# A change to a kernel

A Trainium2 kernel in raw Bass for eight cores. Each change is traced through the code before it is run; then its result is given, and at the end why.

## The inputs

From the reference program:

~~~python
D_MODEL = 1024
BATCH = 1
SEQ = 512
DEPTH = 2
D_MIX = D_MODEL
GLA_HEADS = 4
GLA_DK = 64
GLA_DV = 128
GLA_WIDTH = GLA_HEADS * GLA_DV
GLA_KEY_WIDTH = GLA_HEADS * GLA_DK
GLA_GATE_RANK = 16
GLA_GATE_TEMP = 16.0
GLA_CHUNK = 64
MLA_HEADS = 4
MLA_NOPE = 128
MLA_ROPE = 64
MLA_QK = MLA_NOPE + MLA_ROPE
MLA_DV = 128
MLA_WIDTH = MLA_HEADS * MLA_DV
MLA_Q_RANK = 256
MLA_KV_RANK = 128
ROPE_THETA = 10000.0
Q_BLOCK = 128
EPS = 1e-6
IN_SPLITS = (GLA_KEY_WIDTH, GLA_KEY_WIDTH, GLA_WIDTH, GLA_GATE_RANK, GLA_WIDTH,
             MLA_Q_RANK, MLA_KV_RANK, MLA_ROPE, MLA_WIDTH)
D_IN = sum(IN_SPLITS)
DEPTH_2 = 1
HEAD_DIM = 64
DIL_GROUPS = ((128, 1), (512, 4), (2048, 16))
N_GROUPS = 3
HEADS_PER_GROUP = 4
N_ATTN_HEADS = N_GROUPS * HEADS_PER_GROUP
ATTN_W = N_ATTN_HEADS * HEAD_DIM
ATTN_OUT_W = HEADS_PER_GROUP * HEAD_DIM
BLK = 128
SGU_CHUNK = 128
SGU_GROUPS = 4
SGU_W = 512
SGU_GROUP_W = SGU_W // SGU_GROUPS
N_BRANCH = 2
MEM_LEN = 256
MEM_HEADS = 4
def setup_inputs(seed=0):
    out = dict(first_inputs(seed))
    for name, value in second_inputs(seed + 1).items():
        if name != "x":
            out[name + "_2"] = value
    return out
def setup_inputs(seed=0):
    import zlib
    import numpy as np
    out = dict(_drawn_inputs(seed))
    spreads = {}
    factors = {'b_gla_gate': 8.0,
     'gla_norm_g': 4.099,
     'mla_q_norm_g': 8.0,
     'mla_kv_norm_g': 8.0,
     'q_head_g': 8.0,
     'k_head_g': 8.0,
     'g_mix_2': 6.139,
     'b_gate_2': 3.853,
     'g_sgu_2': 8.0,
     'g_cross_2': 8.0,
     'g_mem_2': 8.0,
     'g_ffn_2': 11.857}
    for name, (base, spread) in spreads.items():
        noise = np.random.default_rng([zlib.crc32(name.encode()), seed]).standard_normal(out[name].shape)
        drawn = base * np.exp(spread * noise) if base else spread * noise
        out[name] = __import__('jax').numpy.asarray(drawn.astype(out[name].dtype))
    for name, factor in factors.items():
        out[name] = (out[name] * factor).astype(out[name].dtype)
    return out
~~~

## The kernel

This version passes the check below. Parts that the changes do not touch are left out, as marked.

~~~python
from contextlib import ExitStack
import numpy as np
import concourse.bass as bass
from concourse import mybir
ALU = mybir.AluOpType
ACT = mybir.ActivationFunctionType
F32 = mybir.dt.float32
F32R = mybir.dt.float32r
I32 = mybir.dt.int32
U32 = mybir.dt.uint32
AX_X = mybir.AxisListType.X
N_CORES = 8
P = 128
S = 512
D = 1024
T = S // P
DK = D // P
# ... lines 18 to 37 left out
DIRECT = ('q2', 'u', 'g', 'bs', 'ba', 'wo2', 'qc', 'oc', 'gu', 'dn')
# ... lines 39 to 42 left out
KEPT = 3 * P
# ... lines 44 to 47 left out
FFN = FF // FFW
FOLDS = 3
HRING = 6
RRING = 3
MORE_SLOTS = 4
LATE_SLOTS = 6
LAST_SLOTS = 8
TEMP_SLOTS = 3
FFN_SLOTS = 4
OLD_SLOTS = 2
EARLY_SLOTS = 4
RING_SLOTS = 12
OWN_RING = 4
UNIT = 1024
# ... lines 62 to 67 stand in the diff
GAINS = [("q_head_g", "q_head_g", 1), ("k_head_g", "k_head_g", 1), ("norm_g", "norm", DK), ("mla_q_norm_g", "mq", 2),
         ("mla_kv_norm_g", "mkv", 1), ("gla_norm_g", "gla", 1), ("b_gla_gate", "bg", 2), ("g_mix_2", "mix", DK),
         ("b_gate_2", "bgate", 16), ("g_sgu_2", "sgu", 4), ("g_cross_2", "cross", DK), ("g_mem_2", "mem", DK),
         ("g_ffn_2", "ffn", DK)]
LAYERED = 7
def alibi_slopes():
    def pow2(n):
        start = 2.0 ** (-8.0 / n)
        return [start ** (i + 1) for i in range(n)]
    s = pow2(8) + pow2(16)[0::2][:4]
    return np.array(sorted(s, reverse=True), np.float32).reshape(3, 4)
SEMAPHORES = [
    "act_exp", "act_sq", "alpha_exp", "alpha_in", "angles", "attn_bias", "c_copied", "c_hi", "c_norm",
# ... lines 81 to 89 left out
    "v_copied", "vm_copied", "vmem_copied", "w_hi", "w_split", "w_split_dve", "w_used", "ws_masked",
    "wst_copied", "x", "x_half", "x_hi", "x_rs", "x_split", "x_squares", "xn", "xn_act", "y_hi", "y_split", "ya", "yc", ] + [f"w_raw{slot}" for slot in range(RRING + MORE_SLOTS + LATE_SLOTS + LAST_SLOTS + TEMP_SLOTS + OLD_SLOTS + FFN_SLOTS + RING_SLOTS - T) if
     slot != RRING + MORE_SLOTS + LATE_SLOTS + LAST_SLOTS + TEMP_SLOTS + OLD_SLOTS + 1]
def weight_units():
    units, blocks = [], {}
    def stream(key, pieces, row0, k_tiles, n, per=2):
        ids = []
        for k0 in range(0, k_tiles, per):
            kk = min(per, k_tiles - k0)
            ids.append((len(units), kk))
            units.append((kk, n, [(name, l, row0 + k0 * P, col, width) for name, l, col, width in pieces]))
        blocks[key] = ids
    for l in range(DEPTH):
# ... lines 103 to 111 left out
        for part_, r in (("wog", 0), ("wom", 512)):
            for b in range(2):
                stream((part_, l, b), [("w_out", l, b * 512, 512)], r, 4, 512)
# ... lines 115 to 133 left out
    for part_ in range(1, 3):
        stream(("vc", part_), values, (part_ + 1) * D // 4, DK // 4, 512)
    for b in range(2):
        stream(("oc", b), [("w_o_cross_2", 0, b * 512, 512)], 0, 4, 512)
    def ffn_in(i):
        stream(("gu", i), [("w_gate_up_2", 0, g * FF + i * FFW, FFW) for g in range(2)], 0, DK, 512)
    def ffn_out(i, halves=range(2)):
        for b in halves:
            stream(("dn", i, b), [("w_down_2", 0, b * 512, 512)], i * FFW, 2, 512)
    ffn_in(0)
    ffn_in(1)
    for i in range(2, FFN):
        ffn_in(i)
        ffn_out(i - 2)
    for b in range(2):
        ffn_out(FFN - 2, [b])
        ffn_out(FFN - 1, [b])
# ... lines 151 to 157 stand in the diff
        self.marks[key] = (sem, self.value[sem])
        return self.marks[key]
class Engine:
    def __init__(self, counts, sems, engine):
        self.counts, self.sems, self.engine = counts, sems, engine
        self.seen, self.last = {}, (None, 0)
    def wait_ge(self, sem, value):
        if value > self.seen.get(id(sem), 0):
            self.engine.wait_ge(sem, value)
            self.seen[id(sem)] = value
    def mark(self, sem, *key, frees=None, by=1):
        name, value = self.counts.add(sem, (sem,) + key, by)
        self.last = (self.sems[name], value)
        if frees is not None:
            self.counts.readers.setdefault(frees, []).append(self.counts.marks[(sem,) + key])
        return by
    def raises(self, key, frees=None):
        return self.sems[key[0]], self.mark(*key, frees=frees)
def program(nc, ctx, known, a, out):
    c = Counts(known)
    sems = {name: ctx.enter_context(nc.semaphore(name)) for name in SEMAPHORES}
    def done(*key):
        if known is None:
            return None, 0
        name, value = known.marks[key]
        return sems[name], value
    def at(*key):
        return done(*key)[1]
    def sb(name, shape, dt=F32):
        return ctx.enter_context(nc.sbuf_tensor(name, shape, dt))
    ident = sb("ident", [P, P])
    fold = sb("fold", [P, OWN])
    with ExitStack() as here:
        w_rings = here.enter_context(nc.sbuf_tensor("w_rings", [P, 2 * HRING, UNIT], F32))
    w_hi = sb("w_hi", [P, HRING, UNIT], F32R)
    w_lo = sb("w_lo", [P, HRING, UNIT], F32R)
    w_raw = sb("w_raw", [P, RRING, UNIT])
# ... lines 195 to 207 left out
    def kb(v):
        return int(v * KB)
    FIRST_AT, X_AT, A_AT = kb(-58), kb(-48), kb(-32)
    def place(name, shape, at, dt=F32):
        with ExitStack() as here:
            if at > FIRST_AT:
                here.enter_context(nc.sbuf_tensor(name + "_pad", [P, (at - FIRST_AT) // 4], F32))
            return here.enter_context(nc.sbuf_tensor(name, shape, dt))
# ... lines 216 to 266 left out
    u_t = place("u_t", [P, 4, OWN], kb(41.5))
    stage = place("stage", [P, AW // 2], kb(42.5))
    folded = place("folded", [P, FOLDS, 256], kb(46.5))
    ident_rs = place("ident_rs", [P, P], kb(50))
    sv = place("sv", [P, SGW], kb(50.5))
    w_st = place("w_st", [P, 4, OWN], kb(52.5))
    sg_b = place("sg_b", [P, 4, OWN], kb(15))
    mixed = place("mixed", [P, 4, OWN], kb(54.5))
    run_hl = place("run_hl", [P, 2, DK, P], kb(0), F32R)
    gate = place("gate", [P, 16, OWN], kb(57.5))
    part = place("part", [P, 8, OWN], kb(61.5))
    mix_own = place("mix_own", [P, DK, OWN], kb(65))
    pct = place("pct", [P, 4, P], kb(65))
# ... lines 280 to 286 stand in the diff
    sv_sq = place("sv_sq", [P, SGW], kb(13))
    km_t = place("km_t", [P, 4, MEM], 0)
    v_mem = place("v_mem", [P, 2, 512], kb(4))
    qc_t = place("qc_t", [P, 4, OWN], kb(8))
    pc = place("pc", [P, 2, MEM], kb(9))
    ya = place("ya", [P, 2, OWN], kb(11))
    pad_keys = place("pad_keys", [P, 2, KEYS], kb(53))
    dist_work = place("dist_work", [P, 3, KEYS], kb(57))
    mem_sq = place("mem_sq", [P, D], kb(46.5))
    mem = place("mem", [P, 2, D], X_AT + kb(4))
    g_fin = place("g_fin", [P, D], X_AT + kb(4))
    f_silu = place("f_silu", [P, 2, OWN], X_AT + kb(8))
    f_prod = place("f_prod", [P, 3, 2, OWN], X_AT + kb(8.5))
    w_more = place("w_more", [P, MORE_SLOTS, UNIT], kb(73))
    w_temp = place("w_temp", [P, TEMP_SLOTS, UNIT], kb(53))
    w_late = place("w_late", [P, LATE_SLOTS, UNIT], kb(16))
    w_early = place("w_early", [P, EARLY_SLOTS, UNIT], kb(45))
    a_raw = place("a_raw", [P, LAST_SLOTS, UNIT], A_AT)
# ... lines 305 to 312 left out
    def tile_columns(t):
        half_, odd = divmod(t, 2)
        return slice(half_ * 2 * P + odd, (half_ + 1) * 2 * P, 2)
# ... lines 316 to 319 left out
    def half_columns(ap, l, half_):
        if l == 0:
            return ap[:, half_ * 2 * P:(half_ + 1) * 2 * P]
        return ap.rearrange("p (g c) -> p g c", c=4)[:, :, 2 * half_:2 * half_ + 2]
# ... lines 324 to 336 left out
        to, six = dst.rearrange("p (t i q) -> p t i q", t=T, q=2), by_six(src).rearrange("p i j -> p j i")
# ... lines 338 to 347 left out
    def run_columns(part_):
        return part_[:, :, P:KEPT].rearrange("p k (q i) -> p k q i", q=2)[:, :, :, OWN:P].bitcast(F32)
    units, blocks = weight_units()
    n_units = len(units)
    direct = {u for key, ids in blocks.items() if key[0] in DIRECT for u, _ in ids}
    split_units = [u for u in range(n_units) if u not in direct]
    turn_of = {u: i for i, u in enumerate(split_units)}
    first_split = turn_of[blocks[("k2p",)][0][0]]
    def ring_row(u):
        n = turn_of[u]
        return n % HRING if n < first_split else (first_split + (n - first_split) % OWN_RING) % HRING
    def ring_before(u):
        n = turn_of[u]
        if n >= first_split + OWN_RING:
            return split_units[n - OWN_RING]
        return split_units[n - HRING] if n >= HRING else None
    def unit_view(ring, u, kk, n):
        return ring[:, ring_row(u), 0:kk * n].rearrange("p (k n) -> p k n", k=kk)
    slots, slot_sem = [], []
    for ring_, n_ in ((w_raw, RRING), (w_more, MORE_SLOTS), (w_late, LATE_SLOTS), (a_raw, LAST_SLOTS),
                      (w_temp, TEMP_SLOTS), (w_old, OLD_SLOTS)):
        slots += [ring_[:, s, :] for s in range(n_)]
    slots += [ring_[:, :] for ring_ in w_ffn] + [w_first[:, :]]
    slot_sem = list(range(len(slots) - 1))
    slots += [w_early[:, s, :] for s in range(EARLY_SLOTS)]
    MORE, LATE = RRING, RRING + MORE_SLOTS
    LAST = LATE + LATE_SLOTS
    TEMP = LAST + LAST_SLOTS
    OLD = TEMP + TEMP_SLOTS
    IN_FFN = OLD + OLD_SLOTS
    FIRST = IN_FFN + FFN_SLOTS
    EARLY = FIRST + 1
    slot_sem.append(IN_FFN)
    slot_sem += [LAST + s for s in range(EARLY_SLOTS)]
    slot_sem[IN_FFN + 1] = TEMP + 1
    IN_RINGS = EARLY + EARLY_SLOTS
    rows = [(first_split + i) % HRING for i in range(OWN_RING, HRING)]
    rows += [s for s in range(HRING) if s not in rows]
# ... lines 386 to 391 stand in the diff
    scored = ("psum_ready", "s", 1, MH - 1, T - 1)
    joins = {0: [(s, None, n_units) for s in range(RRING)]
             + [(EARLY + s, None, RRING + EARLY_SLOTS - 1) for s in range(EARLY_SLOTS)]}
    for u_, *joining in (
            (first_own - 22, FIRST, ("psum_ready", "hT", ("norm", 1), 1, DK // 2 - 1), last_of("wo2", 1)),
            (first_own - 3, OLD, ("gla_intra", 1, 1, 1), n_units),
            (first_own + 15, IN_FFN + 2, ("psum_ready", "pv", 1, MH - 1), n_units),
            (first_own + 16, OLD + 1, ("exps", 1, MH - 1, T - 1), n_units),
            (first_own - 4, MORE + 1, ("psum_ready", "go", 1, 1, 1), n_units),
            (first_own + 2, LATE + 1, ("psum_ready", "krT", 1, 1), last_of("v2p")),
            (first_own + 3, TEMP, ("psum_ready", "knT", 1, MH - 1), last_of("u")),
            (first_own + 4, MORE + 3, ("q_roped", 1), n_units),
            (first_own + 6, LATE + 3, scored, last_of("q2")),
            (first_own + 7, LATE + 0, scored, n_units),
            (first_own + 8, MORE + 0, scored, n_units),
            (first_own + 9, LATE + 2, scored, last_of("v2p")),
            (first_own + 10, LATE + 4, scored, last_of("v2p")),
            (first_own + 11, TEMP + 1, scored, last_of("g", 1)),
            (first_own + 12, TEMP + 2, scored, last_of("g", 3)),
            (first_own + 13, LATE + 5, ("psum_ready", "pT", 1, MH - 1, T - 1), last_of("g", 1)),
            (first_own + 14, MORE + 2, ("y_split", 1, GH + MH - 1), n_units)):
        joins[u_] = [tuple(joining)]
    joins[blocks[("kc",)][0][0] + 8] = [(LATE + s, ("psum_ready", "dv"), n_units) for s in range(1, LATE_SLOTS)]
    half_ = LAST_SLOTS // 2
    joins[first_own + JOIN_S] = [(LAST + s, ("psum_ready", "v2n", 2), n_units) for s in range(half_)]
    first_ffn = blocks[("gu", 0)][0][0]
    joins[first_ffn + JOIN_C] = [(s, ("psum_ready", "vc", 2, 1), n_units) for s in
                                 [LAST + half_ + s_ for s_ in range(half_)] + [IN_RINGS + s_ for s_ in range(2 * (HRING - OWN_RING), RING_SLOTS)]]
    for u_, *joining in (
            (first_ffn + JOIN_A, TEMP, ("psum_ready", "bs", 1), n_units),
            (first_ffn + JOIN_A + 1, TEMP + 2, ("psum_ready", "wo2", 1), n_units),
            (first_ffn + JOIN_B, IN_FFN, ("psum_ready", "cs"), n_units),
            (first_ffn + JOIN_B + 1, IN_FFN + 3, ("psum_ready", "cpT"), n_units),
            (first_ffn + JOIN_B + 2, IN_FFN + 1, ("psum_ready", "cpv"), n_units)):
        joins[u_] = joins.get(u_, []) + [tuple(joining)]
# ... lines 427 to 438 stand in the diff
        kk, n, _ = units[u]
        return slots[slot_of[u]][:, 0:kk * n]
    by_vector = {u for l in range(DEPTH) for key in (("mg", l), ("wog", l, 0), ("wog", l, 1))
                 for u, _ in blocks[key][2 if key[0] == "mg" else 0:]}
    on_dve = [u >= first_own or u in by_vector for u in range(n_units)]
    added = ([("u",)] + [("g", b) for b in range(4)] + [("bs", b) for b in range(2)]
             + [("ba", b) for b in range(2)] + [("qc",)] + [("gu", i) for i in range(FFN)])
    def folded_of(key):
        return folded[:, added.index(key) % FOLDS, :]
    def feature_tiles(ps, n=2):
        return ps.rearrange("p (f r i) -> p r f i", f=n, r=2)
    def by_two(ap):
        return ap.rearrange("p (r f) i -> p r f i", r=2)
    row, n_rows = {}, 0
    for i, (_, name, n) in enumerate(GAINS):
# ... lines 454 to 463 left out
    norms = [("norm", 0), ("norm", 1), "mix"]
    def bank(key):
        b = (known.bank if known else c.bank).get(key, 0)
# ... lines 467 to 469 left out
    def _(engine):
        pe = Engine(c, sems, engine)
        holder, count, done_units, ring = [None] * 8, [0], [0], list(range(8))
        def take(key):
            b = ring[count[0] % len(ring)]
            count[0] += 1
            if holder[b] is not None:
                for reader in (known.readers[holder[b]] if known else []):
# ... lines 478 to 486 left out
        def transposes(key, pieces, dst_n=P):
            ps = take(key)
            for j, (src, off) in enumerate(pieces):
# ... lines 490 to 492 left out
        def product(key, mode, outs, n, hi, lo, x_key=None, sel=token_tile, cols=slice(0, S), k0=0,
# ... lines 494 to 496 left out
            total = sum(kk for _, kk in blocks[key])
            k = 0
            for u, kk in blocks[key]:
                pe.wait_ge(*done("w_split", u))
                wh, wl = (unit_view(r, u, kk, n) for r in (w_hi, w_lo))
                for j in range(kk):
                    if x_key is not None:
                        pe.wait_ge(*done(*x_key, k0 + k))
                    for m in outs:
# ... lines 506 to 521 left out
                        for i, (lhs, rhs) in enumerate(pairs):
# ... lines 523 to 530 left out
                if k < total:
                    done_units[0] += 1
                    ins.then_inc(sems["w_used"], pe.mark("w_used"))
                c.marks[("w_used", u)] = c.marks[("w_used",) if k < total else ("psum_ready",) + key + (outs[-1],)]
# ... lines 535 to 537 left out
        def product_by_token(keys, tiles, hi, lo, x_key=None, k0=0, last=T - 1):
            for t in tiles:
                for key in keys:
                    ps = take(key + (t,))
                    total = sum(kk for _, kk in blocks[key])
                    k = 0
                    for u, kk in blocks[key]:
                        pe.wait_ge(*done("w_split", u))
                        wh, wl = (unit_view(r, u, kk, 512) for r in (w_hi, w_lo))
                        for j in range(kk):
                            if x_key is not None:
                                pe.wait_ge(*done(*x_key, k0 + k))
# ... lines 550 to 554 left out
                        if t == last:
                            done_units[0] += 1
                            if k < total:
                                ins.then_inc(sems["w_used"], pe.mark("w_used"))
                                c.marks[("w_used", u)] = c.marks[("w_used",)]
                    ins.then_inc(sems["psum_ready"], ready(key + (t,)))
                    if t == last:
                        c.marks[("w_used", u)] = c.marks[("psum_ready",) + key + (t,)]
        def mix_transposes(part_, t):
            per = 2 if part_ == "a" else 4
            for k in range(DK):
                if t == T - 1 and k == 0:
                    pe.wait_ge(sems["xn"], at("xn", "mix", t))
                if k == (0 if t < T - 1 else DK // 2):
                    pe.wait_ge(sems["xn_act"], at("xn_act", "mix", t))
                if len(turned[part_]) <= k // per:
                    turned[part_].append(take(("hT", "mix", part_, k // per)))
                at_ = (k % per) * (KEPT - P if part_ == "a" else P) + (P if t == T - 1 else 0)
                ins = nc.tensor.transpose(turned[part_][k // per][:, at_:at_ + P], xn[:, t, k * P:(k + 1) * P], ident[:, :])
                if t > 1 and k % per == per - 1:
                    ins.then_inc(sems["psum_ready"], ready(("hT", "mix", part_, k // per)))
        turned = {"a": [], "b": []}
        def half_transposes(l, half_):
            nm, banks = ("norm", l), []
            for t in (2 * half_, 2 * half_ + 1):
                for k in range(DK):
# ... lines 581 to 585 left out
                    if len(banks) <= k // 2:
                        banks.append(take(("hT", nm, half_, k // 2)))
                    to = banks[k // 2][:, (k % 2) * 2 * P:(k % 2 + 1) * 2 * P]
                    ins = nc.tensor.transpose(tile_in_half(to, t, l), xn[:, t, k * P:(k + 1) * P], ident[:, :])
                    if t % 2 == 1 and k % 2 == 1:
                        ins.then_inc(sems["psum_ready"], ready(("hT", nm, half_, k // 2)))
        def product_by_halves(key, l, n, hi, lo, sel, turned_behind):
            for half_ in range(2):
                banks, k = {}, 0
                for i, (u, kk) in enumerate(blocks[key]):
                    pe.wait_ge(*done("w_split", u))
                    wh, wl = (unit_view(r, u, kk, n) for r in (w_hi, w_lo))
                    for j in range(kk):
                        pe.wait_ge(*done("x_split", ("norm", l), half_, k))
                        for m in (2 * half_, 2 * half_ + 1):
# ... lines 601 to 612 left out
                    if half_ == 1:
                        if k < DK:
                            done_units[0] += 1
                            ins.then_inc(sems["w_used"], pe.mark("w_used"))
                        c.marks[("w_used", u)] = c.marks[("w_used",) if k < DK else ("psum_ready",) + key + (T - 1,)]
                    if half_ == 0 and i == turned_behind:
# ... lines 619 to 622 left out
        for l in range(DEPTH):
# ... lines 624 to 659 left out
            def gla_update(tp):
                for cc in range(2):
                    ps = take(("gu", l, tp, cc))
                    rows_ = slice(64 * cc, 64 * cc + 64)
                    for tt in range(2):
                        t = 2 * tp + tt
                        if 2 * t + cc == NCH - 1:
                            continue
# ... lines 668 to 673 left out
            def gla_out(tp):
# ... lines 675 to 688 left out
                def from_states():
                    for tt in range(2):
                        for cc in range(2):
                            ch = 4 * tp + 2 * tt + cc
                            if ch == 0:
                                continue
# ... lines 695 to 759 left out
            def mla_turn(h):
                for i in range(t0, T):
                    pe.wait_ge(*done("probs", l, h, i))
# ... lines 763 to 765 left out
            def mla_out(h):
# ... lines 767 to 771 left out
                for j in range(T):
                    pe.wait_ge(*done("probs_t", l, h, j))
# ... lines 774 to 795 left out
        def own_product(key, lhs, wait, n=512, ps=None, first=True, final=True):
            if ps is None:
                ps = take(key)
            total = sum(kk for _, kk in blocks[key])
            k = 0
            for u, kk in blocks[key]:
                pe.wait_ge(*done("w_raw", u))
                raw = raw_view(u).rearrange("p (k n) -> p k n", k=kk)
                for j in range(kk):
                    pe.wait_ge(*done(*wait(k)))
# ... lines 806 to 811 left out
                if k < total:
                    ins.then_inc(sems["w_used"], pe.mark("w_used"))
# ... lines 814 to 816 left out
        def turn(key, by=ident):
            ps = take(("T",) + key)
            pe.wait_ge(*done("folded", key))
# ... lines 820 to 830 left out
        def own_transposes(nm, b):
            ps = take(("hT", nm, b))
            pe.wait_ge(sems["own_x"], at("own_x", nm, b))
            for k in range(DK // 2):
                at_ = (b * DK // 2 + k) * P
                ins = nc.tensor.transpose(ps[:, k * OWN:(k + 1) * OWN], x[OWN_ROWS, T - 1, at_:at_ + P],
                                          ident[OWN_ROWS, OWN_ROWS])
            ins.then_inc(sems["psum_ready"], ready(("hT", nm, b)))
# ... lines 839 to 869 left out
        for b in range(4):
# ... lines 871 to 873 left out
            if b == 1:
# ... lines 875 to 880 left out
                ins.then_inc(sems["psum_ready"], ready(("mix",)))
# ... lines 882 to 895 left out
        for g in range(3):
            pe.wait_ge(*done("pt2", g))
# ... lines 898 to 979 left out
    def _(engine):
        act = Engine(c, sems, engine)
        rounded, look_ahead = [0], [LOOK]
        def round_until(n):
            while rounded[0] < min(n, n_units):
# ... lines 985 to 988 left out
                kk, n_, _ = units[u]
                act.wait_ge(*done("w_raw", u))
                if ring_before(u) is not None:
                    act.wait_ge(*done("w_used", ring_before(u)))
# ... lines 993 to 1005 left out
        def square_half(nm, t):
            act.wait_ge(*done("x_half", nm))
            nc.scalar.activation(xn[:, t, 0:D // 2], x[:, t, 0:D // 2], ACT.Square,
                accum_out=st[:, HALF:HALF + 1]).then_inc(sems["half_squares"], act.mark("half_squares", nm))
        def square_tile(nm, t, begin=0):
            act.wait_ge(*done("x", nm, t))
            nc.scalar.activation(xn[:, t, begin:D], x[:, t, begin:D], ACT.Square,
                accum_out=st[:, SS + t:SS + t + 1]).then_inc(sems["x_squares"], act.mark("x_squares", nm, t))
        def norm_squares(nm, tiles):
            round_until(first_units[1] + 1)
            for t in tiles:
                if t == T - 1:
                    square_half(nm, t)
                if t == tiles[0]:
                    act.wait_ge(*done("xn_free", nm))
                square_tile(nm, t, D // 2 if t == T - 1 else 0)
                scale_tile(nm, t)
        def round_mix(part_):
            per, cols = (2, slice(0, KEYS)) if part_ == "a" else (4, slice(KEYS, KEPT))
            n_tok = cols.stop - cols.start
            for k in range(DK):
                ps = bank_of("hT", "mix", part_, k // per, look=-1)
                nc.scalar.activation(a_hi[:, k, cols], ps[:, k % per * n_tok:(k % per + 1) * n_tok], ACT.Copy,
                    scale=gain("mix", k)).then_inc(sems["x_hi"], act.mark("x_hi", "mix", part_, k))
        def round_half(l, half_, ks, look=-1):
            nm = ("norm", l)
            for k in ks:
# ... lines 1033 to 1035 left out
                nc.scalar.activation(half_columns(a_hi[:, k, :], l, half_), half_of_bank(ps, k, l), ACT.Copy,
                    scale=gain(nm, k)).then_inc(sems["x_hi"], act.mark("x_hi", nm, half_, k))
        for l in range(DEPTH):
# ... lines 1039 to 1149 left out
            for b in range(2):
                for t in range(t0, T):
                    ps = bank_of("uq", l, b, t)
                    for hh in range(2):
                        col = QS + 8 * b + 2 * t + hh
                        if (l, b, t) > (0, 0, 1):
                            act.wait_ge(sems["act_sq"], c.value["act_sq"] - 3)
# ... lines 1157 to 1245 left out
        act.wait_ge(*done("xn_free", "mix"))
        square_tile("mix", 1)
        scale_tile("mix", 1)
        square_half("mix", 3)
        square_tile("mix", 3, D // 2)
        scale_tile("mix", 3)
        round_until(mix_units[3] + 1)
        round_mix("a")
        square_tile("mix", 2)
        scale_tile("mix", 2)
# ... lines 1256 to 1351 left out
        def copy_halves(i, look):
            ps = bank_of("gu", i, look=look)
            act.wait_ge(sems["psum_ready"], at("psum_ready", "T", *added[added.index(("gu", i)) - FOLDS]))
# ... lines 1355 to 1358 left out
        for i in range(FFN):
            look = 2 if i >= FFN - 2 else HRING - 1
# ... lines 1361 to 1369 left out
        for b in range(2):
            half_ = slice(b * D // 2, (b + 1) * D // 2)
# ... lines 1372 to 1379 left out
    def _(engine):
# ... lines 1381 to 1384 left out
        def split_low(u):
            kk, n_, _ = units[u]
            dve.wait_ge(sems["w_hi"], at("w_hi", u))
            if ring_before(u) is not None:
                dve.wait_ge(*done("w_used", ring_before(u)))
# ... lines 1390 to 1397 left out
        def lo_past(key, look=None):
# ... lines 1399 to 1404 left out
        def rsqrt(n, scale, sig, first=0, ss=SS, to=RS, rest=-0.5 * EPS, part_=slice(0, P)):
# ... lines 1406 to 1408 left out
            v.tensor_scalar(w, st[part_, ss + first:ss + first + n], -0.5 * scale, rest, ALU.mult,
                ALU.add).then_inc(sems["dve_step"], dve.mark("dve_step"))
# ... lines 1411 to 1414 left out
            v.tensor_scalar(rs.bitcast(I32), rs.bitcast(I32), -1.0, float(0x5f3759df + 2 ** 30 - 2 ** 22), ALU.mult,
                ALU.add).then_inc(sems["dve_step"], dve.mark("dve_step"))
# ... lines 1417 to 1438 left out
        def norm_tile(nm, t):
            rest = -0.5 * EPS
            if t == T - 1 and nm != norms[0]:
                rest = st[:, HALF + 1:HALF + 2]
                dve.wait_ge(sems["half_squares"], at("half_squares", nm))
                v.tensor_scalar(rest, st[:, HALF:HALF + 1], -0.5 / D, -0.5 * EPS, ALU.mult,
                    ALU.add).then_inc(sems["dve_step"], dve.mark("dve_step"))
# ... lines 1446 to 1457 left out
        def split_half(l, half_, ks, look=None):
            nm = ("norm", l)
            for k in ks:
                ps = bank_of("hT", nm, half_, k // 2, look=-1)
                dve.wait_ge(sems["x_hi"], at("x_hi", nm, half_, k | 1))
# ... lines 1463 to 1465 left out
        def split_mix(part_):
            per, cols = (2, slice(0, KEYS)) if part_ == "a" else (4, slice(KEYS, KEPT))
            n_tok = cols.stop - cols.start
            for k in range(DK):
                ps = bank_of("hT", "mix", part_, k // per, look=-1)
                dve.wait_ge(sems["x_hi"], at("x_hi", "mix", part_, k - k % per + per - 1))
# ... lines 1472 to 1474 left out
        def residual(key, b, tiles):
            for t in tiles:
                ps = bank_of(*key, b, t, look=2)
                v.tensor_tensor(x[:, t, b * 512:(b + 1) * 512], x[:, t, b * 512:(b + 1) * 512], ps,
                    ALU.add).then_inc(sems["dve_step"], dve.mark("dve_step", frees=key + (b, t)))
        def residual_tile(key, halves, nm, t, first=0):
            if t == first:
                dve.wait_ge(*dve.last)
            for b in halves:
                ps = bank_of(*key, b, t, look=2)
                name = ("x", nm, t) if b == 1 else ("x_half", nm) if t == T - 1 else STEP
                v.tensor_tensor(x[:, t, b * 512:(b + 1) * 512], x[:, t, b * 512:(b + 1) * 512], ps,
                    ALU.add).then_inc(*dve.raises(name, frees=key + (b, t)))
# ... lines 1488 to 1516 left out
        def angles():
# ... lines 1518 to 1539 left out
            for w, shift in ((0, 0.0), (1, 0.25)):
                sc = sincos[:, w].rearrange("p t d -> p (t d)")
                dve.wait_ge(*dve.last)
                v.tensor_scalar(turns, ang, 1.0 / two_pi, shift, ALU.mult, ALU.add).then_inc(sems["dve_step"],
                    dve.mark("dve_step"))
                dve.wait_ge(*dve.last)
                v.tensor_scalar(turns, turns, magic, None, ALU.add).then_inc(sems["dve_step"], dve.mark("dve_step"))
# ... lines 1547 to 1551 left out
                for piece in parts:
                    dve.wait_ge(*dve.last)
                    v.scalar_tensor_tensor(out=sc, in0=turns, scalar=-piece, in1=sc, op0=ALU.mult,
                        op1=ALU.add).then_inc(sems["dve_step"], dve.mark("dve_step"))
                dve.wait_ge(*dve.last)
                v.tensor_scalar(sc, sc, shift * two_pi, None, ALU.add).then_inc(sems["dve_step"],
# ... lines 1558 to 1563 left out
        for l in range(DEPTH):
# ... lines 1565 to 1598 left out
            dve.wait_ge(sems["psum_ready"], at("psum_ready", "hT", nm, 1, DK // 2 - 1))
# ... lines 1600 to 1603 left out
            v.tensor_reduce(st[:, SS:SS + 4], csq[:, :, 0:256], AX_X, ALU.add).then_inc(sems["dve_step"],
                dve.mark("dve_step"))
            dve.wait_ge(*dve.last)
            v.tensor_reduce(st[:, SS + 4:SS + 8], csq[:, :, 256:384], AX_X, ALU.add).then_inc(sems["dve_step"],
                dve.mark("dve_step"))
            dve.wait_ge(*dve.last)
            v.tensor_reduce(st[:, KPS:KPS + 4], csq[:, :, 384:C_W], AX_X, ALU.add).then_inc(sems["dve_step"],
# ... lines 1611 to 1626 left out
            def rotate(out_ap, src, nh, sig, angle0=0, tiles=T, halves=()):
# ... lines 1628 to 1644 left out
                v.tensor_tensor(out_ap[:, :, :, half:ROPE], ra, rb, ALU.add).then_inc(*dve.raises(sig))
# ... lines 1646 to 1653 left out
            for m in range(2):
                ps = bank_of("logit", l, m)
                dve.wait_ge(*dve.last)
                v.tensor_scalar(z_t[:, m, :], ps, gain(("bg", l), m), None, ALU.add).then_inc(sems["dve_step"],
# ... lines 1658 to 1661 left out
            for m in range(2):
# ... lines 1663 to 1669 left out
                v.tensor_tensor_scan(b_t[:, m, :], scan_keep[:, :], z_t[:, m, :], 0.0, ALU.mult,
                    ALU.add).then_inc(sems["cumulated"], dve.mark("cumulated", l))
# ... lines 1672 to 1704 left out
            for ch in range(NCH - 1):
                tp, tt, cc = ch // 4, (ch // 2) % 2, ch % 2
                ps = bank_of("gu", l, tp, cc)
                for m in range(2):
# ... lines 1709 to 1715 left out
                    else:
                        dve.wait_ge(*dve.last)
                        v.scalar_tensor_tensor(out=states[:, ch + 1, m, :], in0=states[:, ch, m, :],
                            scalar=e_b[:, m, ch * GCH + GCH - 1:ch * GCH + GCH], in1=upd, op0=ALU.mult,
                            op1=ALU.add).then_inc(sems["gla_state"], dve.mark("gla_state", l, ch + 1, frees=fr))
            intra_keep(1)
            for i in range(4):
# ... lines 1723 to 1726 left out
                v.tensor_reduce(st[:, GLA_SS:GLA_SS + 16].rearrange('p (t m q) -> p t m q', t=T, m=2)[:,
                    2 * tp:2 * tp + 2, :, par], buf.rearrange('p (t m d) -> p t m d', t=2, m=2), AX_X,
                    ALU.add).then_inc(sems["og_squares"], dve.mark("og_squares", l, i))
# ... lines 1730 to 1737 left out
            v.tensor_reduce(st[:, SS:SS + 16], k_sq[:, :, :, :].rearrange("p b h d -> p (b h) d"), AX_X,
                ALU.add).then_inc(sems["dve_step"], dve.mark("dve_step"))
            ssk = st[:, SS:SS + 16].rearrange("p (b t h) -> p b t h", b=2, t=T)
            dve.wait_ge(*dve.last)
            v.tensor_tensor(ssk, ssk, st[:, KPS:KPS + 4].unsqueeze(1).unsqueeze(3).to_broadcast([P, 2, T, 2]),
                ALU.add).then_inc(sems["dve_step"], dve.mark("dve_step"))
# ... lines 1744 to 1754 left out
            lo_until(blocks[("mg", l)][-1][0] + 1)
# ... lines 1756 to 1760 left out
            lo_until(blocks[("wog", l, 1)][1][0])
# ... lines 1762 to 1783 left out
            lo_until(blocks[("wog", l, 1)][1][0] + 1)
            residual(("wog", l), 0, range(t0, T))
            def maxima(h):
                for i in range(t0, T):
                    ps = bank_of("s", l, h, i, look=2 if h == 0 else None)
# ... lines 1789 to 1792 left out
                    v.tensor_tensor_reduce(out=ps[:, 0:n], in0=ps[:, 0:n], in1=unseen(l, i),
                        scale=-QK ** (-0.5), scalar=-NEG, op0=ALU.add, op1=ALU.min,
# ... lines 1795 to 1811 left out
            for h in range(MH):
                if h + 1 < MH:
                    maxima(h + 1)
                for j in (1, 3):
# ... lines 1816 to 1820 left out
                    c.marks[("probs_t", l, h, j)] = c.marks[("probs_tv", l, h, j)]
# ... lines 1822 to 1841 left out
            lo_until(blocks[("wom", l, 1)][-1][0] + 3)
            nxt = ("norm", l + 1) if l + 1 < DEPTH else "mix"
            c.marks[("xn_free", nxt)] = c.marks[("mla_y", l, MH - 1)]
        def own_rsqrt(nm):
            dve.wait_ge(sems["own_squares"], at("own_squares", nm))
            rsqrt(1, 1.0 / D, ("own_rs", nm), ss=OWN_SS, to=OWN_RS, part_=OWN_ROWS)
        def own_residual(key, b, nm):
            ps = bank_of(*key, b)
            dve.wait_ge(*dve.last)
            for r in range(2):
                quarter = x[OWN_ROWS, T - 1, b * 512 + r * 256:b * 512 + (r + 1) * 256]
                v.tensor_tensor(quarter, quarter, ps[HALVES[r], 0:256], ALU.add).then_inc(sems["own_x"],
                    dve.mark("own_x", nm, b, frees=key + (b,)))
        def own_split(nm, b):
            ps = bank_of("hT", nm, b)
            own = slice(b * DK // 2, (b + 1) * DK // 2)
            dve.wait_ge(*dve.last)
            v.tensor_tensor(own_g[:, own, :], own_tiles(ps, DK // 2), gains_of(nm, DK // 2, b * DK // 2),
                ALU.mult).then_inc(sems["own_gained"], dve.mark("own_gained", nm, b, frees=("hT", nm, b)))
# ... lines 1861 to 1876 left out
        def copy_halves(key, look=None):
            ps = bank_of(*key, look=look)
            before = added.index(key) - FOLDS
# ... lines 1880 to 1882 left out
        for t in OUT_ORDER[1][:-1]:
            residual_tile(("wom", DEPTH - 1), (0, 1), "mix", t, first=1)
            norm_tile("mix", t)
        lo_until(blocks[("k2p",)][1][0] + 1)
        residual_tile(("wom", DEPTH - 1), (0,), "mix", 2)
        lo_until(blocks[("k2p",)][3][0] + 1)
        residual_tile(("wom", DEPTH - 1), (1,), "mix", 2)
        split_mix("a")
        norm_tile("mix", 2)
        dve.wait_ge(*dve.last)
        own_columns = slice(2 * P - OWN, 2 * P)
        v.tensor_tensor(mix_own[:, :, :], a_hi[:, :, own_columns].bitcast(F32), a_lo[:, :, own_columns].bitcast(F32),
            ALU.add).then_inc(sems["mix_split"], dve.mark("mix_split"))
# ... lines 1896 to 1904 left out
        for t in range(2):
            lo_past(("q2",))
            dve.wait_ge(*dve.last)
            v.tensor_tensor_reduce(out=mem_sq[:, :], in0=mem[:, t, :], in1=mem[:, t, :], scale=1.0,
                scalar=0.0, op0=ALU.mult, op1=ALU.add, accum_out=st[:,
# ... lines 1910 to 1915 left out
        for g in (1, 2, 0):
            ps = bank_of("ds", g)
            for pr in range(2):
                tile = 2 * g + pr
                dve.wait_ge(*dve.last)
                v.scalar_tensor_tensor(out=p2[:, tile, :], in0=dist[:, g, :], scalar=st[:, SLOPE + tile:SLOPE + tile + 1],
                    in1=ps[:, pr * KEYS:(pr + 1) * KEYS], op0=ALU.mult, op1=ALU.add).then_inc(sems["attn_bias"],
# ... lines 1923 to 1927 left out
        lo_past(("v2n", 2), HRING)
# ... lines 1929 to 1932 left out
        step(v.tensor_tensor, lse, lse, mx, ALU.add)
# ... lines 1934 to 1939 left out
        step(v.tensor_tensor, all_, al[:, 0:2], al[:, 2:4], ALU.add)
        step(v.tensor_tensor, all_, all_, al[:, 4:6], ALU.add)
# ... lines 1942 to 1946 left out
        for g in range(3):
            two = p2[:, 2 * g:2 * g + 2, :]
            dve.wait_ge(*dve.last)
            v.tensor_tensor(two, two, weight[:, 2 * g:2 * g + 2].unsqueeze(2).to_broadcast([P, 2, KEYS]),
                ALU.mult).then_inc(sems["p2_scaled"], dve.mark("p2_scaled", g))
        lo_past(("sv", 0), HRING)
        dve.wait_ge(sems["sv_gelu"], at("sv_gelu"))
        dve.wait_ge(*dve.last)
        v.tensor_tensor_reduce(out=sv_sq[:, :], in0=sv[:, :], in1=sv[:, :], scale=1.0, scalar=0.0, op0=ALU.mult,
            op1=ALU.add, accum_out=st[:, SV_SS:SV_SS + 1]).then_inc(sems["dve_step"], dve.mark("dve_step"))
# ... lines 1957 to 1960 left out
        def gate_bias(b):
            ps = bank_of("T", "g", b)
            v.tensor_tensor(by_two(gate[:, 4 * b:4 * b + 4, :]), feature_tiles(ps[:, 0:256]),
                by_two(gains_of("bgate", 4, 4 * b)), ALU.add).then_inc(sems["gate_in"], dve.mark("gate_in", b, frees=("T", "g", b)))
# ... lines 1965 to 1967 left out
        ps = bank_of("mix")
        dve.wait_ge(*dve.last)
        v.tensor_tensor(mixed[:, :, :], own_tiles(ps), gains_of("sgu", 4), ALU.mult).then_inc(sems["dve_step"],
            dve.mark("dve_step", frees=("mix",)))
        step(v.tensor_tensor, mixed[:, :, :], mixed[:, :, :], sg_b[:, :, :], ALU.add)
# ... lines 1973 to 1981 left out
        c.marks[("pt2", 2)] = c.marks[("attn_bias", "pt2")]
# ... lines 1983 to 2001 left out
        for b in range(2):
# ... lines 2003 to 2009 left out
            v.tensor_tensor(whole, whole, second, ALU.add).then_inc(sems["merged"], dve.mark("merged", b))
# ... lines 2011 to 2026 left out
        for i in range(FFN):
            look = (2 if i == FFN - 2 else 1) if i >= FFN - 2 else LOOK_DVE_OWN
            ps = bank_of("T", "gu", i, look=look)
# ... lines 2030 to 2034 left out
            lo_past(("T", "gu", i), look + 1)
        lo_until(n_units)
        dve.wait_ge(sems["load_mem"], at("load_g_fin"))
        for b in range(2):
            own_residual(("dn", FFN - 1), b, "fin")
            half_ = slice(b * D // 2, (b + 1) * D // 2)
            step(v.tensor_tensor, xn[OWN_ROWS, T - 1, half_], x[OWN_ROWS, T - 1, half_], g_fin[OWN_ROWS, half_], ALU.mult)
        rest = st[OWN_ROWS, OWN_REST:OWN_REST + 1]
        dve.wait_ge(sems["own_squares"], at("own_squares", "fin", 0))
        step(v.tensor_scalar, rest, st[OWN_ROWS, OWN_SS:OWN_SS + 1], -0.5 / D, -0.5 * EPS, ALU.mult, ALU.add)
        dve.wait_ge(sems["own_squares"], at("own_squares", "fin", 1))
        rsqrt(1, 1.0 / D, ("own_rs", "fin"), ss=OWN_SS + 1, to=OWN_RS, rest=rest, part_=OWN_ROWS)
# ... lines 2047 to 2050 left out
    def _(engine):
# ... lines 2052 to 2063 left out
        def lo_until(n):
            while split[0] < min(n, n_units):
                u = split[0]
                split[0] += 1
                if on_dve[u]:
                    continue
                kk, n_, _ = units[u]
                pool.wait_ge(sems["w_hi"], at("w_hi", u))
                if ring_before(u) is not None:
                    pool.wait_ge(*done("w_used", ring_before(u)))
                g.tensor_tensor(w_lo[:, ring_row(u), 0:kk * n_], raw_view(u), w_hi[:, ring_row(u),
                    0:kk * n_].bitcast(F32), ALU.subtract).then_inc(sems["w_split"], pool.mark("w_split", u))
# ... lines 2076 to 2101 left out
        for group, cols, first in ((0, slice(0, P), -P), (0, slice(P, 2 * P), -P - 1),
                                   (1, slice(0, P), -3 * P), (1, slice(P, 2 * P), -P),
                                   (2, slice(0, P), -3 * P), (2, slice(P, 2 * P), -P)):
            part_ = dist[:, group, cols]
            pool.wait_ge(*pool.last)
            g.iota(part_.bitcast(I32), [[2, cols.stop - cols.start]], base=first, channel_multiplier=-2).then_inc(
                sems["pool_step"], pool.mark("pool_step"))
            pool.wait_ge(*pool.last)
            g.tensor_copy(part_, part_.bitcast(I32)).then_inc(sems["pool_step"], pool.mark("pool_step"))
        pool.wait_ge(*pool.last)
        g.iota(classes[:, :].bitcast(I32), [[-1, P]], base=P, channel_multiplier=1).then_inc(sems["const"],
            pool.mark("const", "block2"))
        lo_until(n_units)
    @block.sync
    def _(engine):
        sp = Engine(c, sems, engine)
        load = nc.sync.dma_start
        def put(sem, dst, src, key=None, **kw):
            load(dst, src, **kw).then_inc(sems[sem], sp.mark(sem, by=16))
            c.marks[key or (sem,)] = c.marks[(sem,)]
        loaded = [0]
        def load_units(n):
            while loaded[0] < min(n, n_units):
                u = loaded[0]
# ... lines 2126 to 2131 stand in the diff
            return ap.partition_broadcast(n)
        xa = a["x"].rearrange("(t p) d -> p t d", p=P)
        for t in range(T):
            put(f"load_x{t}", x[:, t, :], xa[:, t, :], key=("x", norms[0], t))
            if t == 0:
                put("load_gains", g_rows[0:NROW, :], a["gains"])
            else:
                load_units(t)
        load_units(RRING + 1)
        put("load_place_sg_b", st[:, TRG + AT:TRG + 2 * AT].bitcast(I32), a["positions"], key=("place_read",))
        load_units(RRING + EARLY_SLOTS)
        put("load_small", gate_up[:, :, :], a["w_gla_gate_up"].rearrange("l r n -> r l n"))
        for l in range(DEPTH):
            put("load_small", headg[:, l, 0, :], spread(a["q_head_g"][l, NOPE:QK], P))
            put("load_small", headg[:, l, 1, :], spread(a["k_head_g"][l, NOPE:QK], P))
        for i in range(T):
            put("load_small", masks[:, mask_at[i]:mask_at[i + 1]], spread(a["pad"][0:(i + 1) * P], P))
        put("load_small", masks[:, mask_at[T]:mask_at[T] + 2 * P], spread(a["pad"][0:2 * P], P))
        put("load_small", ws[:, :, :], a["w_sgu_own"].rearrange("g t s -> t g s"))
        load_units(2 * RRING + EARLY_SLOTS)
        sp.wait_ge(*done("w_split", RRING + EARLY_SLOTS - 1))
        put("load_place_sg_b", pad_keys[:, :, :].rearrange("p w k -> p (w k)"), spread(a["pad"][S:S + 2 * KEYS], P), key=("pad_read",))
        def load_past(*key, look=LOOK):
# ... lines 2155 to 2161 stand in the diff
        put("load_mem", g_fin[:, :], spread(a["g_final_2"], P), key=("load_g_fin",))
        load_units(n_units)
        for b, ready in enumerate(("result_act", "result")):
            half_ = slice(b * D // 2, (b + 1) * D // 2)
            sp.wait_ge(sems[ready], at(ready))
            put("stored", out[:, half_], xn[OWN_ROWS, T - 1, half_])
        sp.wait_ge(sems["stored"], 2 * 16)
    return c
NAMES = ["w_gla_gate_up", "q_head_g", "k_head_g", "mem_2", "g_final_2"]
def packed_weights(inputs):
    units, _ = weight_units()
    out = np.zeros((len(units), P, UNIT), np.float32)
    for u, (kk, n, pieces) in enumerate(units):
        at = 0
        for name, l, row, col, width in pieces:
            block = np.asarray(inputs[name])[l, row:row + kk * P, col:col + width].reshape(kk, P, width)
# ... lines 2178 to 2181 left out
def core_inputs(core, x_all, positions, w_sgu, b_sgu):
# ... lines 2183 to 2193 left out
    rows = w_sgu[:, own, :]
    odd_keys = rows[:, :, odd::2]
    if odd:
        even_keys = rows[:, :, 0::2]
    else:
        even_keys = np.concatenate([np.zeros((4, OWN, 1), np.float32), rows[:, :, 1:P - 1:2]], axis=2)
    return {"x": tiles, "positions": angle_places.reshape(AT, P).T, "pad": pad_orders,
            "w_sgu_own": np.concatenate([odd_keys, even_keys], axis=2), "b_sgu_own": b_sgu[:, own]}
def kernel(**inputs):
    import concourse.bacc as bacc
    from concourse.bass_utils import run_bass_kernel_spmd
    gains = [np.asarray(inputs[name]).reshape(-1, np.asarray(inputs[name]).shape[-1])[:, 0:n * P].reshape(-1, P)
             for name, _, n in GAINS]
    shared = {name: np.ascontiguousarray(inputs[name]) for name in NAMES}
    shared["gains"] = np.concatenate(gains)
    shared["weights"] = packed_weights(inputs)
    in_maps = []
    for core in range(N_CORES):
        own = core_inputs(core, np.asarray(inputs["x"])[0], np.asarray(inputs["positions"])[0],
                          np.asarray(inputs["w_sgu_spatial_2"])[0], np.asarray(inputs["b_sgu_spatial_2"])[0])
        arrays = {**shared, **{name: np.ascontiguousarray(arr) for name, arr in own.items()}}
        in_maps.append({"in_" + name: arr for name, arr in arrays.items()})
    counts = None
    for _ in range(2):
        nc = bacc.Bacc("TRN2", target_bir_lowering=False, num_devices=1,
                       dynamic_dma_scratch_size=1024)
        aps = {name[3:]: nc.dram_tensor(name, arr.shape, mybir.dt.from_np(arr.dtype), kind="ExternalInput").ap()
               for name, arr in in_maps[0].items()}
# ... lines 2222 to 2227 stand in the diff
        run, odd = divmod(core, 2)
        result[0, run * P + odd:(run + 1) * P:2] = r.results[core]["out_0"]
    return result
~~~

## The check

Each version is built for the chip and then run in the instruction-level simulator with its race detector on. The run must end, and the outputs must be finite and agree with the reference within bounds. A version can fail by a data race, a semaphore race, a deadlock, NaN or inf, wrong values, a read of memory that it has not written, or a refusal by the build. The simulator fills memory that was never written with NaN and refuses most reads of bytes that still belong to an earlier tile.

## Change 1, to the kernel above

~~~diff
--- before.py
+++ after.py
@@ -62,6 +62,7 @@
 JOIN_A, JOIN_B, JOIN_C = 10, 20, 16
 JOIN_R = 22
 JOIN_S = 39
+PAIRS_FROM, PAIR_WITHIN = ("g", 2), 6
 LOOK = 4
 LOOK_DVE = 3
 LOOK_DVE_OWN = 4
@@ -151,7 +152,7 @@
     return units, blocks
 class Counts:
     def __init__(self, known):
-        self.known, self.value = known, {}
+        self.known, self.value, self.paired = known, {}, set()
         self.marks, self.readers, self.bank, self.units = {}, {}, {}, {}
     def add(self, sem, key, by=1):
         self.value[sem] = self.value.get(sem, 0) + by
@@ -280,7 +281,8 @@
     yc = place("yc", [P, CH, OWN], kb(67))
     m_hl = place("m_hl", [P, 2, DK, MEM], A_AT + kb(16), F32R)
     own_sq = place("own_sq", [P, D], kb(57))
-    w_ffn = [place(f"w_ffn{s}", [P, UNIT], kb(at_)) for s, at_ in enumerate((0, 4, 69, 9))]
+    w_ffn_two = place("w_ffn_two", [P, 2, UNIT], 0)
+    w_ffn = [w_ffn_two[:, s, :] for s in range(2)] + [place(f"w_ffn{s}", [P, UNIT], kb(at_)) for s, at_ in ((2, 69), (3, 9))]
     w_old = place("w_old", [P, OLD_SLOTS, UNIT], FIRST_AT)
     w_first = place("w_first", [P, UNIT], X_AT)
     own_g = place("own_g", [P, DK, OWN], X_AT + kb(2))
@@ -386,6 +388,16 @@
     slots += [w_rings[:, s + half_, :] for part_ in (rows[0:HRING - OWN_RING], rows[HRING - OWN_RING:]) for half_ in (0, HRING)
               for s in part_]
     slot_sem += list(range(FIRST, FIRST + RING_SLOTS))
+    ring_slot = {row_: IN_RINGS + i for i, row_ in enumerate(
+        s + half_ for part_ in (rows[0:HRING - OWN_RING], rows[HRING - OWN_RING:]) for half_ in (0, HRING) for s in part_)}
+    two_slots = {}
+    for ring_, first_, firsts in ((w_raw, 0, [0]), (w_more, MORE, [0, 2]), (w_late, LATE, [0, 2, 4]),
+                                  (a_raw, LAST, [0, 2, 4, 6]), (w_temp, TEMP, [1]), (w_old, OLD, [0])):
+        for s in firsts:
+            two_slots[first_ + s, first_ + s + 1] = ring_[:, s:s + 2, :]
+    two_slots[IN_FFN, IN_FFN + 1] = w_ffn_two[:, :, :]
+    for s in range(0, 2 * HRING, 2):
+        two_slots[ring_slot[s], ring_slot[s + 1]] = w_rings[:, s:s + 2, :]
     first_own = blocks[("k2p",)][0][0]
     def last_of(*key):
         return blocks[key][-1][0]
@@ -427,12 +439,27 @@
     u_ = first_own + JOIN_R
     joins[u_] = joins.get(u_, []) + [(IN_RINGS + s_, ("psum_ready", "wom", 1, 1, OUT_ORDER[1][-1]), n_units) for s_ in range(2 * (HRING - OWN_RING))]
     slot_of, freed_by, free = [], [], []
-    for u in range(n_units):
+    paired = c.paired
+    while len(slot_of) < n_units:
+        u = len(slot_of)
         free = [entry for entry in joins.get(u, []) + free if entry[2] >= u]
-        slot, event, last_unit = free.pop(0)
-        slot_of.append(slot)
-        freed_by.append(event)
-        free.append((slot, ("w_used" if u in direct else "w_split", u), last_unit))
+        takes = free[0:1]
+        if blocks[PAIRS_FROM][0][0] <= u < n_units - 1:
+            free = [entry for entry in joins.get(u + 1, []) + free if entry[2] >= u]
+            near = {entry[0]: entry for entry in free[0:PAIR_WITHIN] if entry[2] > u}
+            two = [(free.index(near[b]), free.index(near[a_]), a_, b) for a_, b in two_slots if a_ in near and b in near]
+            takes = free[0:1]
+            if two:
+                _, _, a_, b = min(two, key=lambda entry: max(entry[0:2]))
+                takes = [near[a_], near[b]]
+                paired.add(u)
+            elif u + 1 in joins:
+                joins[u + 1] = []
+        for i, entry in enumerate(takes):
+            free.remove(entry)
+            slot_of.append(entry[0])
+            freed_by.append(entry[1])
+            free.append((entry[0], ("w_used" if u + i in direct else "w_split", u + i), entry[2]))
     def slot_semaphore(n):
         return f"w_raw{n}" if n < FIRST + RING_SLOTS - T else f"load_x{n - (FIRST + RING_SLOTS - T)}"
     def raw_view(u):
@@ -2126,6 +2153,14 @@
                 kk, n_, _ = units[u]
                 if freed_by[u] is not None:
                     sp.wait_ge(*done(*freed_by[u]))
+                if u in paired:
+                    sp.wait_ge(*done(*freed_by[u + 1]))
+                    rows_of_two = a["weights"][u:u + 2].rearrange("t p n -> (t p n)").rearrange("(p m) -> p m", p=P)
+                    put(slot_semaphore(slot_sem[slot_of[u]]), two_slots[slot_of[u], slot_of[u + 1]].rearrange(
+                        "p s n -> p (s n)"), rows_of_two, key=("w_raw", u))
+                    c.marks[("w_raw", u + 1)] = c.marks[("w_raw", u)]
+                    loaded[0] += 2
+                    continue
                 put(slot_semaphore(slot_sem[slot_of[u]]), raw_view(u), a["weights"][u, :, 0:kk * n_], key=("w_raw", u))
                 loaded[0] += 1
         def spread(ap, n):
@@ -2155,7 +2190,7 @@
             if known is not None:
                 load_units(known.units[key] + look)
             sp.wait_ge(sems["psum_ready"], at("psum_ready", *key))
-        load_past("hT", "mix", "b", 1, look=24)
+        load_past("hT", "mix", "b", 1, look=23)
         put("load_place_sg_b", sg_b[:, :, :].rearrange("p g t -> p (g t)"), spread(a["b_sgu_own"].rearrange("g t -> (g t)"), P))
         put("load_mem", mem[:, :, :], a["mem_2"][0].rearrange("(t p) d -> p t d", p=P), key=("load_memory",))
         load_past("hT", "ffn", 1, look=EARLY - HRING)
@@ -2222,6 +2257,8 @@
         out = nc.dram_tensor("out_0", (OWN, D), F32, kind="ExternalOutput").ap()
         with ExitStack() as ctx:
             counts = program(nc, ctx, counts, aps, out)
+    for u in counts.paired:
+        shared["weights"][u:u + 2] = shared["weights"][u:u + 2].transpose(1, 0, 2).reshape(2, P, UNIT)
     r = run_bass_kernel_spmd(nc, in_maps, core_ids=list(range(N_CORES)))
     result = np.empty((1, S, D), np.float32)
     for core in range(N_CORES):
~~~

### Trace

1. Hunks in order.
 - Constants `PAIRS_FROM, PAIR_WITHIN = ("g", 2), 6`.
 - `Counts` gains the set `paired`.
 - `w_ffn0` and `w_ffn1` become one buffer, `w_ffn_two` of [P, 2, UNIT] at 0; `w_ffn2` (69) and `w_ffn3` (9) keep their places.
 - `ring_slot` and `two_slots` name the slot pairs that are adjacent in memory.
 - The slot assignment loop may give units u and u+1 an adjacent pair, and may draw in `joins[u + 1]` one unit early.
 - `load_units` issues one DMA for a pair, on the semaphore of the first slot, and copies the mark to u+1.
 - A look-ahead drops from 24 to 23.
 - The host interleaves each pair's weight rows in DRAM.

2. Placement of `w_ffn_two`. UNIT is 1024 fp32, 4096 bytes, so slots 0 and 1 cover 0 to 4 and 4 to 8 KiB. The old list `(0, 4, 69, 9)` gave exactly these, and index 2 is still 69 and index 3 still 9. The list order matters because `slots += [ring_[:, :] for ring_ in w_ffn]` indexes it. The first two entries are now access patterns rather than tensors; slicing one with `[:, :]` is the same operation as `half_columns` does on `a_hi[:, k, :]`. No byte moves.

3. Are the pairs really adjacent? `w_raw` has 3 slots and pair (0,1). `w_more` has 4: (0,1),(2,3). `w_late` has 6, `a_raw` 8, `w_old` 2. `w_temp` pair (1,2) lies inside 3. For the rings, `slots` is extended in the order of `part_`, `half_`, `s`, and `ring_slot` enumerates the same order with value `IN_RINGS + i`. With HRING 6, the pairs (0,1) ... (10,11) of `w_rings` rows never straddle anything but one [P, 12, UNIT] tensor. `ring_slot[s]` therefore names the slot whose view is `w_rings[:, s, :]`. Each pair view flattens to 2048 contiguous elements per partition.

4. Does the DRAM image match? The DMA source is `a["weights"][u:u+2]` flattened and recut as [128, 2048]. The host assigns `transpose(1, 0, 2).reshape(2, P, UNIT)`: flat order p, t, n. Row p of the source is then unit u's row p (1024 values) followed by unit u+1's row p. The destination row is slot a then slot b, with `takes = [near[a_], near[b]]`, so u goes to a and u+1 to b. The reshape of a transposed view is a copy, so the assignment does not overwrite its own source.

5. Do the cores see it? `in_maps` was built earlier, but from `{**shared, ...}`, holding the same array object; `shared["weights"][u:u + 2] = ...` writes in place. Pairs cannot overlap, since after a pair `len(slot_of)` has grown by two. The host loop runs once, after both builds, using `counts.paired` of the last one; the assignment depends on constants and not on `known`, so both builds agree. Short units: the single load takes `0:kk * n`, while the pair load takes all of UNIT; the image was allocated with `np.zeros`, and each slot is UNIT wide.

6. The assignment loop by hand. Before ("g", 2): `takes = free[0:1]`, then remove and append, the same as the old pop. From ("g", 2), at a trip with no pair and `u + 1 in joins`: the joiners go to the front of `free`, `joins[u + 1]` is emptied, u takes the first entry, and the next trip does not add them again. With a pair, u and u+1 are consumed together and the next trip starts at u+2, so `joins[u + 1]` is not revisited. Expiry: `near` demands `entry[2] > u`, which covers u+1. Slot TEMP+1 expires at ("g", 1) and so never pairs. At the last unit `u < n_units - 1` is false and a single is taken.

7. Is a slot overwritten too soon? `sp.wait_ge(*done(*freed_by[u]))` precedes the branch, and `sp.wait_ge(*done(*freed_by[u + 1]))` comes before the DMA. Both slots' former readers have finished. For the pair (IN_FFN, IN_FFN+1) the first events are `cs` and `cpv`, both waited for. `km_t` at 0 and `v_mem` at 4 KiB are thus covered.

8. Semaphores: can two DMAs in flight share one? A pair raises slot a's semaphore by 16. The earlier increment on it belonged to slot a's former occupant, whose `w_used` or `w_split` follows its own `w_raw` wait, so that DMA has landed in full. The Trainium skill's DMA page warns of in-flight DMAs that share a semaphore; here the second is issued only after the first was waited on. Slot b's semaphore is merely not raised. Shared entries: FIRST shares IN_FFN's semaphore and ends at ("wo2", 1), while IN_FFN enters behind `cs`. EARLY shares LAST's and was retired at unit 6. IN_FFN+1 uses TEMP+1's, retired at ("g", 1).

9. Does unit u+1's reader wait on the right thing? `c.marks[("w_raw", u + 1)] = c.marks[("w_raw", u)]`, so it waits for slot a's semaphore at the same value. If slot a is reloaded first, the count is only higher, and the pair's DMA had completed by then. `Engine.seen` is keyed by semaphore and skips only a value already waited for.

10. Can the SP queue block for ever? A pair takes entries among the first 6 of `free`, whose order is by last use, so its event belongs to an earlier unit or to an earlier psum event. A joiner may be needed one unit earlier: for instance unit first_ffn+15 may wait for `("vc", 2, 1)`, which depends only on units before first_ffn. The joiners behind `cs`, `cpT` and `cpv` can be drawn at units first_ffn+19 to +21 at the earliest, and they too wait on earlier work. The `dv` join at kc+8 moves to kc+7 at most; the PE lines for that stretch are left out.

11. Rounding: `load_units(n)` can end at n+1 after a pair. `look=23` then gives at most the old 24 before `sg_b` and `mem` are loaded, so those loads are not pushed past more units. The later `g_fin` load is needed only at the kernel's end, so one more unit ahead of it harms nothing. `load_units(n_units)` cannot overrun, since no pair starts at the last unit.

12. Weighing: the riskiest new access is the two-slot DMA write, closed by the wait on `freed_by[u + 1]`, with its data order closed by the in-place host transpose. The remaining doubt is a cyclic wait from the earlier joins or reordered slots in lines left out. The forecast is that the version passes.

Verdict before the run: it passes the check (chance of passing: 82 in 100).

### Result

The version passed the check. It also gave the right result on a Trainium2 chip.

## Why change 1 passed

A near version read memory that it had not written, or went out of bounds:

~~~text
RuntimeError: Attempt to read data for sbuf tensor w_ffn0 (id: 153) accessed memory that's potentially conflicting with
  - w_ffn_two (line 216, 
~~~

From that version to this one:

~~~diff
--- before.py
+++ after.py
@@ -282,6 +282,6 @@
     m_hl = place("m_hl", [P, 2, DK, MEM], A_AT + kb(16), F32R)
     own_sq = place("own_sq", [P, D], kb(57))
-    w_ffn = [place(f"w_ffn{s}", [P, UNIT], kb(at_)) for s, at_ in enumerate((0, 4, 69, 9))]
     w_ffn_two = place("w_ffn_two", [P, 2, UNIT], 0)
+    w_ffn = [w_ffn_two[:, s, :] for s in range(2)] + [place(f"w_ffn{s}", [P, UNIT], kb(at_)) for s, at_ in ((2, 69), (3, 9))]
     w_old = place("w_old", [P, OLD_SLOTS, UNIT], FIRST_AT)
     w_first = place("w_first", [P, UNIT], X_AT)
~~~

The easiest place to break is the memory under FFN slots 0 and 1. A pair is loaded by one DMA through `two_slots[IN_FFN, IN_FFN + 1] = w_ffn_two[:, :, :]`, while `raw_view` reads each unit through `slots`, filled from `w_ffn`. Both names must be one tensor. The line that secures this is `w_ffn = [w_ffn_two[:, s, :] for s in range(2)] + ...`: the single views are slices of the buffer that the pair DMA writes.

The near version placed `w_ffn0` and `w_ffn1` as separate tensors at 0 and 4 KiB and then `w_ffn_two` over the same 8 KiB. The addresses agreed, but the simulator tracks bytes by tensor. Its message says a read of `w_ffn0` met memory potentially conflicting with `w_ffn_two`: the pair DMA is the only printed write through `w_ffn_two`, and `raw_view` then reads the same bytes under the old name. The rule comes from the message and the check's statement that most reads of bytes that still belong to an earlier tile are refused.

The other risks close too: both `freed_by` waits precede the pair's DMA, u+1 inherits u's mark, and the host's `transpose(1, 0, 2)` makes each partition's row unit u followed by unit u+1.

The trace in hindsight. The forecast was right. Step 2 decided it, though it argued from bytes and indexing ("No byte moves") and did not say that the shared name matters; the near version kept the same bytes and failed.

The slot counts and pairs of step 3 recount correctly. In step 10, "unit first_ffn+15" is only the earliest unit that could draw those joiners, since `JOIN_C` is 16.

Step 10 rested partly on left-out PE lines; the pass settles that doubt about a cyclic wait, and the in-place host edit of `shared["weights"]`. The chip run gave the right result as well.

To carry over. When a change loads two slots as one wider buffer, check that the single-slot views are slices of that same tensor, since the simulator refuses most reads of bytes written through one tensor when they are read through a second tensor placed at the same address.
